# A change to a kernel

A Trainium2 kernel in raw Bass. Each change is traced through the code before it is run; then its result is given, and at the end why.

## The inputs

From the reference program:

~~~python
D_MODEL = 1024
BATCH = 1
SEQ = 512
DEPTH = 2
N_META = 16
N_A_LAYERS = DEPTH // 2
N_B_LAYERS = DEPTH - N_A_LAYERS
NORM_EPS = 1e-6
GDN_QK_HEADS = 8
GDN_V_HEADS = 16
GDN_DK = 128
GDN_DV = 128
GDN_CONV = 4
GDN_CHUNK = 64
GDN_QK_W = GDN_QK_HEADS * GDN_DK
GDN_V_W = GDN_V_HEADS * GDN_DV
GDN_CONV_W = 2 * GDN_QK_W + GDN_V_W
GDN_IN_W = GDN_CONV_W + GDN_V_W + 2 * GDN_V_HEADS
MLA_HEADS = 16
MLA_NOPE = 128
MLA_ROPE = 64
MLA_V = 128
MLA_Q_RANK = 256
MLA_KV_RANK = 128
MLA_QK = MLA_NOPE + MLA_ROPE
MLA_V_W = MLA_HEADS * MLA_V
MLA_IN_W = MLA_Q_RANK + MLA_V_W
ROPE_THETA = 10000.0
Q_BLOCK = 128
DEPTH_2 = 1
CTX_LEN = 256
GRID_W = 64
EPS = 1e-6
MIX_WIDTH = D_MODEL
GLA_WIDTH = MIX_WIDTH // 2
DIFF_WIDTH = MIX_WIDTH - GLA_WIDTH
GLA_HEADS = 4
GLA_DV = GLA_WIDTH // GLA_HEADS
GLA_DK = GLA_DV // 2
GLA_QK = GLA_HEADS * GLA_DK
GLA_GATE_RANK = 16
GLA_GATE_NORM = 16.0
GLA_CHUNK = 64
DIFF_HEADS = 4
DIFF_DV = DIFF_WIDTH // DIFF_HEADS
DIFF_DH = DIFF_DV // 2
def setup_inputs(seed=0):
    out = dict(first_inputs(seed))
    for name, value in second_inputs(seed + 1).items():
        if name != "x":
            out[name + "_2"] = value
    return out
def setup_inputs(seed=0):
    import zlib
    import numpy as np
    out = dict(_drawn_inputs(seed))
    spreads = {}
    factors = {'post_norm': 2.68,
     'gdn_out_norm': 2.867,
     'kv_norm': 4.585,
     'kv_latent_norm': 3.91,
     'mla_q_latent_norm': 8.0,
     'ctx_2': 2.813,
     'b_mod_2': 7.285,
     'norm1_g_2': 8.0,
     'gla_gate_up_2': 3.482,
     'gla_gate_bias_2': 8.0,
     'gla_norm_g_2': 8.0,
     'diff_q_norm_g_2': 8.0,
     'diff_k_norm_g_2': 8.0,
     'diff_lambda_q_2': 64.0,
     'diff_lambda_k_2': 8.0,
     'diff_norm_g_2': 64.0,
     'norm2_g_2': 8.0}
    for name, (base, spread) in spreads.items():
        noise = np.random.default_rng([zlib.crc32(name.encode()), seed]).standard_normal(out[name].shape)
        drawn = base * np.exp(spread * noise) if base else spread * noise
        out[name] = __import__('jax').numpy.asarray(drawn.astype(out[name].dtype))
    for name, factor in factors.items():
        out[name] = (out[name] * factor).astype(out[name].dtype)
    return out
~~~

## The kernel

This version passes the check below. Parts that the changes do not touch are left out, as marked.

~~~python
from contextlib import ExitStack
import concourse.bass as bass
import numpy as np
from concourse import mybir
F32 = mybir.dt.float32
ALU = mybir.AluOpType
ACT = mybir.ActivationFunctionType
AX = mybir.AxisListType
P = 128
D = 1024
KD = D // P
SEQ = 512
N_META = 16
L = SEQ + N_META
HALF = L // 2
C = 88
NCH = L // C
HC = NCH // 2
EPS = 1e-6
QK_HEADS, V_HEADS = 8, 16
# ... lines 21 to 23 left out
B32 = 32
MATS = 2 * NCH
MLA_HEADS = 16
# ... lines 27 to 37 left out
def _layout():
    at, out = 0, {}
    for name, n in (("ident", P), ("incl", C), ("strict", C), ("level", LEVELS * B32), ("level0t", B32), ("ident32", B32),
# ... lines 41 to 46 left out
def _tables():
    c = np.zeros((P, CONST_W), np.float32)
    def put(name, a):
        at, n = CONST[name]
# ... lines 51 to 55 left out
    lv = np.zeros((C, LEVELS, B32), np.float32)
    j = np.arange(B32)
    for l in range(LEVELS):
        b = (i % B32) >> l
        lv[:, l] = (b[:, None] % 2 == 1) & ((j >> l)[None, :] == b[:, None] - 1)
    put("level", lv)
    put("level0t", ((j % 2 == 1)[None, :] & (j[None, :] == (i % B32)[:, None] + 1)).astype(np.float32))
    put("ident32", (i[:, None] % B32 == j[None, :]).astype(np.float32))
# ... lines 64 to 114 left out
assert _at == P
GDN_SIDES = 240
REUSED = {
# ... lines 118 to 121 left out
    "dex": ("side_ev", GDN_SIDES), "gzero": ("t_d", 40), "mt_d": ("vn_d", 48),
    "lam_s": ("vk_d", 40), "dnx": ("st_d", 40), "drope": ("sqo_d", 0), "dmx": ("sq_d", 8), "da": ("gincl_d", 8),
    "osq": ("dmin_d", 40), "oss_d": ("qk_d", 8), "dmerge": ("nprep", 8), "gabs": ("attn_d", 8),
 "gde": ("invP", 48), "kdd_d": ("invT", 96), "snap_d": ("conv", 32),
# ... lines 126 to 131 left out
class Chain:
# ... lines 133 to 140 left out
    def leave(self, per):
        assert self.n == per, (self.n, per)
def two_blocks(nc, t):
    ctx = ExitStack()
    with ctx:
# ... lines 146 to 159 left out
        PS = ctx.enter_context(nc.psum_tensor("PS", [P, 8, 512], F32))
# ... lines 161 to 183 left out
        def halves(bank, rows=P):
            return PS[0:rows, bank:bank + 2, 0:HALF]
# ... lines 186 to 202 left out
        K_GC, K_EGN, K_BETA, K_KD, K_G = range(5)
# ... lines 204 to 208 left out
        egbn = scr[:, a + 4 * L:a + 6 * L].rearrange("p (h n) -> p h n", h=2)
        act6 = scr[:, a + 6 * L:a + 12 * L].rearrange("p (t n) -> p t n", t=6)
        a += 12 * L
        R = [scr[:, a + k * 2 * L:a + (k + 1) * 2 * L] for k in range(8)]
        qkb = [x.rearrange("p (t n) -> p t n", t=2) for x in (R[0], res[:, 0:2 * L])]
        DT = R[1][0:C]
        kkm, kqm = R[2][0:C, 0:L], R[2][0:C, L:2 * L]
        gincl = R[2][0:C]
        NT = R[3][0:C]
        AT = R[4][0:C]
        Ub = [R[5][0:C], res[0:C, 2 * L:4 * L]]
        TUc = R[6][0:C, 0:2 * MATS * B32].rearrange("p (w n) -> p w n", w=2)
        P6 = R[6][2 * B32:C, 0:MATS * 64]
        T64 = res[0:64, 4 * L:4 * L + MATS * 64]
        Pc = R[7][0:C, 0:MATS * B32]
        osqs = res[:, 6 * L:8 * L]
        egb = scr[:, a + 16 * L:a + 18 * L].rearrange("p (h n) -> p h n", h=2)
        knat = scr[0:C, a + 18 * L:a + 18 * L + NCH * P]
        a += 18 * L + NCH * P
        oraw = scr[:, a:a + 2 * L]
        r2 = scr[:, a + 2 * L:a + 4 * L]
        assert a + 4 * L <= SCR_N
# ... lines 231 to 235 left out
        hcb = [hn_all[0:C, KD * L + x:KD * L + x + 60].rearrange("p (k c h) -> p k c h", k=5, h=2) for x in (1536, 1620)]
# ... lines 237 to 240 left out
        ROWS = [slice(0, B32), slice(B32, 2 * B32), slice(2 * B32, C)]
        def blk(ap, m, r, q):
            return ap[r, m * C + q.start:m * C + q.stop]
        def blks(ap, r, q):
            return ap.rearrange("p (m n) -> p m n", m=MATS)[r, :, q]
        HAB = "ab"
        OUT_MEANS = ("ms0a", "ms0b", "ms1a", "ms1b")
# ... lines 248 to 280 stand in the diff
            s0 s1 s2 wm_in side_mm side_ev conv silu sq_d r_d gincl_d dperm dsc dtr dnsq
            dmin_d dt_d qk_d kk oss dnr lam_e nprep attn_d gscan invA invB invP invT ks_d t_d w_d vn_d vk_d ds_d
            st_d o_d oe_d sqo_d sso r2_d og_d act_chain dve_chain act_g dve_g go0 go1 go2 go3 gout
            gout_ev go_sq go_acc go_ms go_rstd gres mres act_chain2 dve_chain2 msq mms mrstd mhn md_in md_mm
# ... lines 285 to 289 left out
        s.update({n: s[old] for n, (old, _) in REUSED.items()})
        def up(name, n):
            return s[name], n + REUSED.get(name, (None, 0))[1] + (name in CREDITED)
# ... lines 293 to 311 left out
        def gemm_out_pe(pe, n, src, banks, early=None, late=None):
            def rows(m, ks):
                for k in ks:
                    for h, x in enumerate(banks):
# ... lines 316 to 333 left out
            for h, x in enumerate(banks):
                ins = nc.tensor.matmul(PS[:, 4 + h, 0:x.stop - x.start], const("mean_d"), gacc[:, x], start=True, stop=True)
            ins.then_inc(s[n + "o_ms"], 1)
        HALVES = (slice(0, HALF), slice(HALF, L))
# ... lines 338 to 410 left out
        assert SB_ + 32 <= KV0 and 26 * L <= KV0
# ... lines 412 to 425 left out
        PIECES = [(0, "z"), (0, "ka"), (0, "kb"), (0, "v0"), (0, "v1"), (0, "vm"), (0, "qn"), (0, "qr")]
        for h_ in range(1, MLA_HEADS):
            PIECES += [(h_, "z"), (h_, "qn"), (h_, "qr"), (h_, "ka"), (h_, "kb")]
            if h_ % 2 == 0:
                PIECES += [(h_, "v0"), (h_, "v1"), (h_, "vm")]
        def piece_no(h, kind):
            return PIECES.index((h, kind)) + 1
        def last_piece(h):
            return max(k for k, x in enumerate(PIECES) if x[0] == h) + 1
# ... lines 435 to 463 left out
        def mla_pe(pe):
            mm = nc.tensor.matmul
            for k in range(KD):
                pe.wait_ge(*up("msq", k + 1))
                for h in range(2):
                    ins = mm(PS[:, 6 + h, 0:HALF], const("mean_d"), sqm[:, k, h * HALF:(h + 1) * HALF],
# ... lines 470 to 472 left out
            for k in range(KD):
                f = dict(start=(k == 0), stop=(k == KD - 1))
                pe.wait_ge(*up("mhn", k + 1))
                for c in range(2):
                    for h in range(2):
                        ins = mm(PS[:, 2 * c + h, 0:HALF], wslot(0, 256)[:, k, c * P:(c + 1) * P],
                                 hkv[:, k, h * HALF:(h + 1) * HALF], **f)
# ... lines 480 to 489 left out
            for h in range(2):
                ins = mm(PS[:, 2 + h, 0:HALF], const("fold"), krt[:, h * HALF:(h + 1) * HALF], start=True, stop=True)
            ins.then_inc(s["krf"], 1)
            def piece(h, kind, part=None):
                p, j = divmod(h, 2)
                n = piece_no(h, kind)
                if kind == "z" and part != 1 and j == 0:
                    pe.wait_ge(*up("mh%d" % (p % 2), (p // 2 + 1) * MROW))
                if n > 1 and part != 1:
                    pe.wait_ge(*up("pev", n - 1))
                o = PS[:, 7, :]
                if kind == "z":
                    ks = range(KD) if part is None else range(4 * part, 4 * part + 4)
                    for k in ks:
                        ins = mm(o, wz_pair(p)[:, k, j * P:(j + 1) * P], hq[:, k, :], start=(k == 0), stop=(k == KD - 1))
                    if part == 0:
                        return
                elif kind in ("qn", "qr"):
# ... lines 508 to 510 left out
                elif kind in ("ka", "kb"):
                    x = slice(0, KEYS[1]) if kind == "ka" else slice(KEYS[1], L)
                    ins = mm(PS[:, 7, 0:x.stop - x.start], wkv_pair(p)[:, j, 0:P], ckv[:, x], start=True, stop=True)
                elif kind == "vm":
# ... lines 515 to 524 left out
            for h in range(2):
                mm(PS[:, h, 0:HALF], const("mean_128"), latsq0[:, h * HALF:(h + 1) * HALF], start=True, stop=True)
# ... lines 527 to 558 left out
            for n in range(MLA_HEADS):
                nxt = n + 1 < MLA_HEADS
# ... lines 561 to 594 left out
        def mla_act(act):
# ... lines 596 to 657 left out
            for n in range(MLA_HEADS):
                nxt = n + 1 < MLA_HEADS
# ... lines 660 to 797 left out
        IN_SLOTS = [(1536, 32, "down"), (256, 256, "gk"), (0, 256, "gq"), (512, 256, "gv"), (768, 256, "gv"),
# ... lines 799 to 802 left out
        for n_, (_, w_, kind_) in enumerate(IN_SLOTS):
# ... lines 804 to 811 left out
        def b2_sp(sp):
# ... lines 813 to 816 left out
            def in_slot(n):
                at, w, _ = IN_SLOTS[n]
# ... lines 819 to 1067 left out
        def b2_act(act):
# ... lines 1069 to 1138 left out
            for z in range(2):
# ... lines 1140 to 1142 left out
                last = cum[:, z, :, (P - 1 if z == 0 else 0)::P]
                A(gdec[:, z], last, ACT.Exp).then_inc(s["gdx"], 1)
# ... lines 1145 to 1183 left out
        def b2_dve(dve):
# ... lines 1185 to 1188 left out
            dve.wait_ge(*up("side_ev", SIDES))
# ... lines 1190 to 1214 left out
            for n, (x, _, w, _) in enumerate(tiles8):
# ... lines 1216 to 1260 left out
            link(V.scalar_tensor_tensor(out=Yf, in0=Yf, scalar=0.0, in1=Yt, op0=ALU.min, op1=ALU.subtract))
# ... lines 1262 to 1268 left out
            for z in range(2):
# ... lines 1270 to 1273 left out
                TT(kdd.rearrange("p k (c n) -> p k c n", n=P), cz[:, :, :, e:e + 1].broadcast_to([P, 2, 6, P]), cz,
                   ALU.subtract).then_inc(s["gde"], 1)
# ... lines 1276 to 1281 left out
                for n, c in enumerate(order):
# ... lines 1283 to 1294 left out
            def levels(z):
                for l in range(7):
# ... lines 1297 to 1302 left out
                    ref = ref.broadcast_to([P, 2, SEQ // (2 * b), b])
                    qi, ki = (1, 0) if z == 0 else (0, 1)
                    TT(E[:, :, :, qi, :], cx[:, :, :, qi, :], ref, ALU.subtract)
                    TT(E[:, :, :, ki, :], ref, cx[:, :, :, ki, :], ALU.subtract).then_inc(s["gexp_in"], 1)
# ... lines 1307 to 1351 left out
        def _(sp):
# ... lines 1353 to 1386 left out
            def used(name, n):
                sp.wait_ge(*up("side_mm", side_no(name, n)))
# ... lines 1389 to 1394 left out
            used("kb", 0)
# ... lines 1396 to 1398 left out
            for i in range(QK_HEADS):
                used("m0", i)
                mod_weights(i, 1)
                if i + 2 < QK_HEADS:
                    used("kb", i + 1)
                    qk_weights(i + 2)
                used("m1", i)
                mod_weights(i, 2)
                if i + 1 < QK_HEADS:
                    used("m2", i)
                    mod_weights(i + 1, 0)
                if i + 2 < QK_HEADS:
                    used("v1b", i + 1)
                    v_weights(i + 2)
                if i + 1 < QK_HEADS:
                    used("z1b", i)
                    z_weights(i + 1)
            gemm_out_sp(sp, "g", t["gdn_w_out"][0], up("side_mm", side_no("m2", QK_HEADS - 1)),
                        up("side_mm", side_no("z1b", QK_HEADS - 1)))
            sp.wait_ge(*up("h_out", 16))
            sp.wait_ge(*up("side_mm", SIDES))
# ... lines 1420 to 1423 left out
        def _(pe):
# ... lines 1425 to 1444 left out
            for k in range(KD):
                pe.wait_ge(*up("sq0_done", k + 1))
                for h in range(2):
                    ins = mm(PS[:, 6 + h, 0:HALF], const("mean_d"), sq0[:, k, h * HALF:(h + 1) * HALF],
# ... lines 1449 to 1451 left out
            for c in range(NCH):
# ... lines 1453 to 1455 left out
            ins.then_inc(s["ba_mm"], 1)
            pe.wait_ge(*up("ba_ev", 1))
            mm(PS[0:C, 0, 0:96], const("incl", C), GV[:, K_G * 96:K_G * 96 + 96], start=True, stop=True)
# ... lines 1459 to 1470 stand in the diff
                slot_, m, sem = {"q": (0, 0, "s0"), "k": (0, 1, "s0"), "v0": (1, 0, "s1"), "v1": (1, 1, "s1"),
                                 "z0": (2, 0, "s2"), "z1": (2, 1, "s2")}[name[:-1]]
                if ks[0] == 0:
                    if m == 0 and b == 0:
                        pe.wait_ge(*up(sem, (n + 1) * (32 if sem == "s0" else 16)))
                    begin(name, n)
                o = PS[:, side_bank(name, n), 0:HALF]
                for k in ks:
                    ins = mm(o, wslot(slot_, 256)[:, k, m * P:(m + 1) * P], hn[:, k, b * HALF:(b + 1) * HALF],
                             start=(k == 0), stop=(k == KD - 1))
                if ks[-1] == KD - 1:
                    ins.then_inc(s["side_mm"], 1)
            def gates(name, n):
                b = begin(name, n)
                x = 2 * int(name[1]) + HAB.index(name[2])
                pe.wait_ge(*up("gincl_d", n + 1))
                mm(PS[:, b, 0:HALF], ones[0:C, :], gincl[:, x * HALF:(x + 1) * HALF], start=True, stop=True)\
                    .then_inc(s["side_mm"], 1)
            def natural(name, n):
                b = begin(name, n)
                if name[0] == "v":
                    pe.wait_ge(*up("silu", 4 * n + 3 + int(name[1])))
                    src = act6[:, 2 + int(name[1]), :]
                else:
                    pe.wait_ge(*up("qk_d", n + 1))
                    src = qkb[n % 2][:, 1, :]
                for j in range(HC):
                    c = HC * HAB.index(name[-1]) + j
                    ins = nc.tensor.transpose(PS[0:C, b, j * P:(j + 1) * P], src[:, c * C:(c + 1) * C], ident)
                ins.then_inc(s["side_mm"], 1)
            def out_mean(name, n):
                b = begin(name, n)
                x = 2 * int(name[2]) + HAB.index(name[3])
                pe.wait_ge(*up("oe_d", 6 * n + 6))
                mm(PS[:, b, 0:HALF], const("mean_128"), osqs[:, x * HALF:(x + 1) * HALF], start=True, stop=True)\
# ... lines 1506 to 1514 left out
            def mod_columns(name, n):
                b = begin(name, n)
                pe.wait_ge(*up("side_ev", side_no("m2", n)))
# ... lines 1518 to 1520 left out
            def squares(w, n):
                if w == 0:
                    pe.wait_ge(*up("sq_d", n + 1))
                else:
                    pe.wait_ge(*up("rev", 2 * n + 1))
                for b in range(2):
                    ins = mm(PS[:, 4 + b, 0:HALF], ones, lrn[:, (2 * w + b) * HALF:(2 * w + b + 1) * HALF],
                             start=True, stop=True)
                ins.then_inc(s["rr"], 1)
            def products(w, n):
# ... lines 1531 to 1534 left out
                qk_ = qkb[n % 2]
                for c in range(NCH):
                    x = slice(c * C, (c + 1) * C)
                    ins = mm(PS[0:C, 4 + c // HC, (c % HC) * C:(c % HC + 1) * C], qk_[:, 1, x], qk_[:, 1 - w, x],
                             start=True, stop=True)
                ins.then_inc(s["kk"], 1)
            def level0(n):
                pe.wait_ge(*up("nprep", n + 1))
                for m in range(MATS):
                    for r in ROWS:
# ... lines 1545 to 1551 stand in the diff
                    mod_columns(name, n)
                elif name[0:2] == "ms":
# ... lines 1554 to 1563 stand in the diff
                Uc = TUc[:, 1].rearrange("p (m n) -> p m n", m=MATS)
                Pc_ = Pc.rearrange("p (m n) -> p m n", m=MATS)
                T64_ = T64.rearrange("p (m n) -> p m n", m=MATS)
                P6_ = P6.rearrange("p (m n) -> p m n", m=MATS)
                for l in range(1, LEVELS):
                    pe.wait_ge(*up("invT", i * 12 + l))
                    for m in range(MATS):
# ... lines 1571 to 1578 stand in the diff
                    for m in range(MATS):
                        x = slice(m * B32, (m + 1) * B32)
                        for r in ROWS:
                            mm(PS[r, 1, x], Uc[r, m, 0:r.stop - r.start], Pc_[r, m, :], start=True, stop=True)
# ... lines 1583 to 1619 stand in the diff
                todo = [(x, k) for x in scan_side(i) for k in range(KD)]
                def fill(j):
                    for (name, of), k in todo[len(todo) * j // 24:len(todo) * (j + 1) // 24]:
                        dense(name, of, range(k, k + 1))
# ... lines 1624 to 1631 stand in the diff
                        pe.wait_ge(*up("st_d", i * 5 + c))
                        mm(PS[0:C, 0, 0:256], qk_[:, 1, x], Sst[c % 2], start=True, stop=True).then_inc(s["ks_d"], 1)
                    fill(4 * c)
                    if c > 0:
                        pe.wait_ge(*up("t_d", i * 5 + c))
                    for h in range(2):
                        rhs = tbuf[:, h * P:(h + 1) * P] if c > 0 else vnat[:, h * 6 * P:h * 6 * P + P]
                        ins = mm(PS[0:C, 0, 256 + h * P:256 + (h + 1) * P], mat(U, 6 * h + c), rhs, start=True,
# ... lines 1640 to 1651 stand in the diff
                        o = PS[:, 2 + c % 2, h * C:(h + 1) * C]
                        if c > 0:
                            mm(o, Sst[c % 2][:, h * P:(h + 1) * P], egb[:, h, x], start=True, stop=False)
                        ins = mm(o, vnb[c % 2][:, h * P:(h + 1) * P], mat(AT, 6 * h + c), start=(c == 0), stop=True)
                    ins.then_inc(s["o_d"], 1)
                    fill(4 * c + 3)
                    if n < QK_HEADS:
                        if c == 0:
# ... lines 1660 to 1667 stand in the diff
            squares(1, 0)
            item("v1a", 0)
            item("v1b", 0)
            products(0, 0)
            products(1, 0)
            level0(0)
            for i in range(QK_HEADS):
                invert(i)
                scan(i)
            for name in OUT_MEANS:
                item(name, QK_HEADS - 1)
            pe.wait_ge(*up("oe_d", 6 * QK_HEADS))
            gemm_out_pe(pe, "g", og, HALVES, up("og_d", QK_HEADS - 1), up("og_d", QK_HEADS))
# ... lines 1681 to 1683 left out
        def _(act):
# ... lines 1685 to 1703 left out
            for n, name in enumerate(("c", "cctx")):
# ... lines 1705 to 1724 left out
            def ready(name, n):
                act.wait_ge(*up("side_mm", side_no(name, n)))
                return PS[:, side_bank(name, n), 0:HALF]
            def half(name):
                return HAB.index(name[-1])
            def raw(name, n):
                c = ("q", "k", "v0", "v1").index(name[:-1])
                b = half(name)
                src = ready(name, n)
                if n > 0 or c >= 2:
                    act.wait_ge(*up("conv", n * 4 + c - 1))
                    act.wait_ge(*up("silu", n * 4 + c - 1))
                tile = (n, n + 8, n * 2 + 16, n * 2 + 17)[c]
                A(acc[c % 2][:, b * HALF:(b + 1) * HALF], src, ACT.Copy, scale=CONV[:, 3, tile:tile + 1])
                A(pre[c % 2][:, 3 + b * HALF:3 + (b + 1) * HALF], src, ACT.Copy).then_inc(s["side_ev"], 1)
# ... lines 1740 to 1747 left out
            def zgate(name, n):
                src = ready(name, n)
                if name == "z0a":
                    act.wait_ge(*up("og_d", n))
                b = half(name)
                A(act6[:, 4 + int(name[1]), b * HALF:(b + 1) * HALF], src, ACT.Silu).then_inc(s["side_ev"], 1)
            def decay(name, n):
                src = ready(name, n)
                if n > 0:
                    act.wait_ge(*up("attn_d", n))
                b = half(name)
                A(egbn[:, int(name[1]), b * HALF:(b + 1) * HALF], src, ACT.Exp).then_inc(s["side_ev"], 1)
            def pair_decay(n):
                act.wait_ge(*up("dmin_d", n * 5 + 5))
                A(DT, DT, ACT.Exp).then_inc(s["dt_d"], 1)
# ... lines 1763 to 1769 left out
            def natural(name, n):
                ready(name, n)
                at = HC * P * half(name)
                o = knat[:, at:at + HC * P] if name[0] == "k" else vnat[:, 6 * P * int(name[1]) + at:6 * P * int(name[1]) + at + HC * P]
                A(o, PS[0:C, side_bank(name, n), 0:HC * P], ACT.Copy).then_inc(s["side_ev"], 1)
            def out_log(name, n):
                src = ready(name, n)
                x = 2 * int(name[2]) + half(name)
                A(r2[:, x * HALF:(x + 1) * HALF], src, ACT.Ln, bias=eps).then_inc(s["side_ev"], 1)
            def out_rstd(n):
                act.wait_ge(*up("side_ev", side_no("ms1b", n)))
                A(r2, r2, ACT.Exp, scale=-0.5).then_inc(s["r2_d"], 1)
            def mod_row(name, n):
                ready(name, n)
                j = int(name[1])
                A(modrow[:, 256 * j:256 * j + 256], PS[:, side_bank(name, n), 0:256], ACT.Copy).then_inc(s["side_ev"], 1)
            def mod_cols(n):
                ready("mt", n)
                A(mod[:, n * 12:n * 12 + 12], PS[:, side_bank("mt", n), 0:12], ACT.Copy).then_inc(s["side_ev"], 1)
# ... lines 1789 to 1793 left out
                x = slice(c * C, (c + 1) * C)
                A(oraw.rearrange("p (h n) -> p h n", h=2)[:, :, x], src, ACT.Copy)
                A(osqs.rearrange("p (h n) -> p h n", h=2)[:, :, x], src, ACT.Square).then_inc(s["oe_d"], 1)
# ... lines 1797 to 1833 stand in the diff
                if n < QK_HEADS:
                    norm_log(0, n)
                    if i == 0:
                        act.wait_ge(*up("h_out", 16))
                    output(0, i)
                    raw("v0b", n)
                    norm_log(1, n)
                    norm_exp(n)
                    raw("v1a", n)
                    output(1, i)
                    raw("v1b", n)
                    output(2, i)
                    silu(2, n)
                    zgate("z0a", i)
# ... lines 1848 to 1854 left out
                else:
                    for c in range(NCH):
# ... lines 1857 to 1860 left out
            for name in ("qa", "qb", "ka", "kb"):
                raw(name, 0)
            silu(0, 0)
            raw("v0a", 0)
            decay("g0a", 0)
            decay("g0b", 0)
            silu(1, 0)
            square(0)
            raw("v0b", 0)
            decay("g1a", 0)
            decay("g1b", 0)
# ... lines 1872 to 1874 left out
            raw("v1a", 0)
            raw("v1b", 0)
# ... lines 1877 to 1879 left out
            for i in range(QK_HEADS):
                invert(i)
                scan(i)
            for name in OUT_MEANS:
                out_log(name, QK_HEADS - 1)
            out_rstd(QK_HEADS - 1)
# ... lines 1886 to 1889 left out
        def _(dve):
# ... lines 1891 to 1907 left out
            dve_link(V.tensor_tensor(g3[1], ba[:, :, 16:32], dtb.rearrange("p (o h) -> p o h", o=1)
                                     .broadcast_to([C, NCH, 16]), ALU.add))
# ... lines 1910 to 1916 left out
            V.tensor_tensor(GVk[:, K_G], g3[1], nega.rearrange("p (o h) -> p o h", o=1).broadcast_to([C, NCH, 16]),
# ... lines 1918 to 1920 left out
            V.tensor_tensor(gx[5], PS[0:C, 1, 0:96], GV[:, 0:96], ALU.subtract).then_inc(s["dve_g"], 1)
# ... lines 1922 to 1927 left out
            def convolve(c, n):
                tile = (n, n + 8, n * 2 + 16, n * 2 + 17)[c]
                dve.wait_ge(*up("side_ev", side_no(("qb", "kb", "v0b", "v1b")[c], n)))
                for j in range(3):
                    ins = V.scalar_tensor_tensor(out=acc[c % 2], in0=pre[c % 2][:, j:j + L], scalar=CONV[:, j, tile:tile + 1],
                                                 in1=acc[c % 2], op0=ALU.mult, op1=ALU.add)
                    if j < 2:
                        dve_link(ins)
                    else:
                        ins.then_inc(s["conv"], 1)
# ... lines 1938 to 1940 left out
            rep = lambda ap: ap.rearrange("p (o n) -> p o n", o=1).broadcast_to([C, 2, L])
            def chunk_gates(n):
                hc = hcb[n % 2]
                dve_link(V.tensor_copy(hc[:, :, :, :], GVk[:, :, :, 2 * n:2 * n + 2]))
                V.tensor_tensor(gincl.rearrange("p (h c n) -> p h c n", h=2, n=C),
# ... lines 1946 to 1963 stand in the diff
            def pair_mask(w, n):
                dve.wait_ge(*up("kk", 2 * n + w + 1))
                V.tensor_tensor(b3((kkm, kqm)[w]), PS[0:C, 4:6, 0:HALF].rearrange("p b (c n) -> p b c n", n=C),
                                const(("strict", "incl")[w], C).rearrange("p (a b n) -> p a b n", a=1, b=1)
                                .broadcast_to([C, 2, HC, C]), ALU.mult).then_inc(s["km_d"], 1)
            def pair_matrix(n):
                dve.wait_ge(*up("dt_d", n + 1))
                dve.wait_ge(*up("km_d", 2 * n + 1))
                dve_link(V.tensor_tensor(h2(NT), h2(DT), rep(kkm), ALU.mult))
                n4 = NT.rearrange("p (h c n) -> p h c n", h=2, n=C)
                V.tensor_tensor(n4, n4, hcb[n % 2][:, K_BETA].rearrange("p c (h o) -> p h c o", o=1)
                                .broadcast_to([C, 2, NCH, C]), ALU.mult).then_inc(s["nprep"], 1)
            ident32 = const("ident32", C).rearrange("p (o n) -> p o n", o=1).broadcast_to([C, MATS, B32])
            c12 = lambda ap: ap.rearrange("p (m n) -> p m n", n=B32)
            def start_inverse(n):
                dve.wait_ge(*up("nprep", n + 1))
                for r in ROWS:
                    w = r.stop - r.start
                    ins = V.tensor_tensor(c12(TUc[:, 1])[r, :, 0:w], blks(NT, r, r),
                                          CT[r, CONST["level0t"][0]:CONST["level0t"][0] + w]
                                          .rearrange("p (o n) -> p o n", o=1).broadcast_to([w, MATS, w]), ALU.mult)
                dve_link(ins)
                V.tensor_tensor(c12(TUc[:, 1]), ident32, c12(TUc[:, 1]), ALU.subtract)
                dve.wait_ge(*up("invA", n * 7 + 1))
                dve_link(V.tensor_tensor(c12(Pc), c12(PS[0:C, 4, 0:MATS * B32]), level(0), ALU.mult))
                V.tensor_tensor(c12(TUc[:, 0]), ident32, c12(Pc), ALU.subtract).then_inc(s["invT"], 1)
            def level(l):
                return const("level", C)[:, l * B32:(l + 1) * B32].rearrange("p (o n) -> p o n", o=1)\
                    .broadcast_to([C, MATS, B32])
            def pairs(n, l):
                dve.wait_ge(*up("invA", n * 7 + l + 1))
                V.tensor_tensor(c12(Pc), c12(PS[0:C, 0, 0:MATS * B32]), level(l), ALU.mult).then_inc(s["invP"], 1)
# ... lines 1996 to 2002 stand in the diff
                dve.wait_ge(*up("r2_d", n + 1))
                dve_link(V.scalar_tensor_tensor(out=oraw, in0=oraw, scalar=col("gdnout"), in1=r2, op0=ALU.mult,
                                                op1=ALU.mult))
            def out_gate(n):
                dve.wait_ge(*up("side_ev", side_no("z1b", n)))
                V.tensor_tensor(og[:, 2 * n:2 * n + 2, :], h2(oraw), act6[:, 4:6, :], ALU.mult).then_inc(s["og_d"], 1)
            def invert(i):
                n = i + 1
                nxt = n < QK_HEADS
                U = Ub[i % 2]
                for l in range(1, LEVELS):
# ... lines 2014 to 2048 stand in the diff
                if i > 0:
                    out_gate(i - 1)
                dve.wait_ge(*up("invB", i * 6 + 6))
                V.tensor_copy(blks(U, slice(0, 64), c), PS[0:64, 2, 0:MATS * 24].rearrange("p (m n) -> p m n", m=MATS))\
                    .then_inc(s["invT"], 1)
            def scan(i):
                n = i + 1
                nxt = n < QK_HEADS
                hc = hcb[i % 2]
                for c in range(NCH):
# ... lines 2059 to 2067 left out
                    for o, kind, done in ((vkb, K_KD, "vk_d"), (vnb[c % 2], K_BETA, "vn_d")):
                        if kind == K_KD and c == NCH - 1:
                            continue
                        V.tensor_tensor(h2(o), h2(PS[0:C, 0, 256:512]),
                                        hc[:, kind, c, :].rearrange("p (h o) -> p h o", o=1).broadcast_to([C, 2, P]),
                                        ALU.mult).then_inc(s[done], 1)
                    if c < NCH - 1:
# ... lines 2075 to 2085 left out
                    if nxt:
                        if c == 1:
                            normalise(n)
                        if c == 2:
                            convolve(2, n)
                        if c == 3:
                            pair_mask(0, n)
                            convolve(3, n)
# ... lines 2094 to 2096 left out
                if nxt:
                    start_inverse(n)
            V.memset(Ub[0], 0.0)
            V.memset(TUc, 0.0)
# ... lines 2101 to 2108 stand in the diff
            pair_mask(1, 0)
            pair_matrix(0)
            start_inverse(0)
            convolve(3, 0)
            dve.wait_ge(*up("h_out", 16))
            V.memset(T64, 0.0)
            V.memset(Ub[1], 0.0)
            for i in range(QK_HEADS):
                invert(i)
                scan(i)
            out_scale(QK_HEADS - 1)
            out_gate(QK_HEADS - 1)
# ... lines 2121 to 2142 left out
~~~

## The check

Each version is built for the chip and then run in the instruction-level simulator with its race detector on. The run must end, and the outputs must be finite and agree with the reference within bounds. A version can fail by a data race, a semaphore race, a deadlock, NaN or inf, wrong values, a read of memory that it has not written, or a refusal by the build. The simulator fills memory that was never written with NaN and refuses most reads of bytes that still belong to an earlier tile. The race detector takes semaphore waits and drains, with what follows from them, as order. Queue order serves between TensorE's matmuls and transposes, except in the row-tile case below; on another engine it does not order a compute instruction's write after an earlier compute instruction's read, whatever the distance. It also counts as data races, when nothing orders them, two engines on one PSUM bank and 32-partition quadrant, reads included; two matmuls from different row tiles of one tiling mode into one bank and quadrant; and two Pool instructions in which different Q7 cores both read or both write the same 16 partitions, the cores being counted from each operand's start partition. A wait on an engine's compute instruction covers its earlier compute instructions. Most reads of SBUF or PSUM bytes last written under another tensor's name are refused, padding included.

## Change 1, to the kernel above

~~~diff
--- before.py
+++ after.py
@@ -248,33 +248,55 @@
         SCAN_SIDE = ("v0b", "v1a", "v1b", "z0a", "z0b", "z1a", "z1b")
         LAST_SIDE = ("z0b", "z1a", "z1b")
         def beside(i, l, part):
-            own, following, out = {
-                (1, 0): (("m0",), ("qa",), ()), (1, 1): ((), ("qb",), ()),
-                (2, 0): ((), ("ka",), ()), (2, 1): ((), ("kb",), ()),
-                (3, 0): (("m1",), (), OUT_MEANS), (3, 1): (("v0na", "v0nb"), ("g0a", "g0b"), ()),
-                (4, 0): (("v1na", "v1nb"), ("g1a", "g1b"), ()), (4, 1): (("kna", "knb"), (), ()),
-                (5, 0): ((), (), ()), (5, 1): ((), (), ()),
-                (6, 0): (("m2",), (), ()), (6, 1): (("mt",), (), ())}[l, part]
-            return [(x, i - 1) for x in out if i > 0] + [(x, i + 1) for x in following if i + 1 < QK_HEADS] + \
-                   [(x, i) for x in own]
-        def tail(i):
-            return ("v0a", i + 1) if i + 1 < QK_HEADS else ("z0a", i)
+            nxt = i + 1 < QK_HEADS
+            q = lambda name, a, b: [(name, i + 1, a, b)] if nxt else []
+            v0 = lambda a, b: [("v0a", i + 1, a, b)] if nxt else [("z0a", i, a, b)]
+            g = lambda name: [(name, i + 1, 0, 1)] if nxt else []
+            own = lambda name: [(name, i, 0, 1)]
+            out = lambda name: [(name, i - 1, 0, 1)] if i > 0 else []
+            return {(1, 0): q("qa", 0, 4) + own("v0na"), (1, 1): q("qa", 4, 8) + own("m0") + own("v0nb"),
+                    (2, 0): q("qb", 0, 4) + out("ms0a") + own("v1na"), (2, 1): q("qb", 4, 8) + out("ms0b") + own("v1nb"),
+                    (3, 0): q("ka", 0, 4) + g("g0a") + out("ms1a"), (3, 1): q("ka", 4, 8) + g("g0b") + out("ms1b") + own("m1"),
+                    (4, 0): q("kb", 0, 4) + g("g1a") + own("kna"), (4, 1): q("kb", 4, 8) + g("g1b") + own("knb"),
+                    (5, 0): v0(0, 2), (5, 1): v0(2, 4) + own("m2"), (6, 0): v0(4, 8), (6, 1): own("mt")}[l, part]
         def scan_side(i):
             if i + 1 == QK_HEADS:
                 return [(x, i) for x in LAST_SIDE]
             return [(x, i if x[0] == "z" else i + 1) for x in SCAN_SIDE]
+        DENSE = tuple(x + y for x in ("q", "k", "v0", "v1", "z0", "z1") for y in HAB)
         SIDE = [(x, 0) for x in ("qa", "qb", "ka", "kb", "v0a", "g0a", "g0b", "v0b", "g1a", "g1b", "v1a", "v1b")]
+        SMALL0 = len(SIDE)
         for i_ in range(QK_HEADS):
-            for l_ in range(1, 5):
-                SIDE += beside(i_, l_, 0) + beside(i_, l_, 1)
-            SIDE += [tail(i_)] + beside(i_, 6, 0) + beside(i_, 6, 1) + scan_side(i_)
+            for l_ in range(1, 7):
+                for part_ in range(2):
+                    SIDE += [(x, n_) for x, n_, _, b_ in beside(i_, l_, part_) if b_ == (KD if x in DENSE else 1)]
+            SIDE += scan_side(i_)
         SIDE += [(x, QK_HEADS - 1) for x in OUT_MEANS]
         SIDES = len(SIDE)
-        assert SIDES == GDN_SIDES, SIDES
+        assert SIDES == GDN_SIDES
+        NUMBER = {x: k + 1 for k, x in enumerate(SIDE)}
+        BANK = {}
+        dense_, small_ = 0, 0
+        for k_, x_ in enumerate(SIDE):
+            if k_ < SMALL0 or x_[0] in DENSE or x_[0] in OUT_MEANS and x_[1] == QK_HEADS - 1:
+                BANK[x_] = 6 + dense_ % 2
+                dense_ += 1
+            elif x_[0] == "m2":
+                BANK[x_] = 5
+            elif x_[0] == "mt":
+                BANK[x_], small_ = 3, 1
+            else:
+                BANK[x_] = 3 + small_ % 3
+                small_ += 1
         def side_no(name, n):
-            return SIDE.index((name, n)) + 1
+            return NUMBER[name, n]
         def side_bank(name, n):
-            return 6 + side_no(name, n) % 2
+            return BANK[name, n]
+        def before(name, n):
+            k = side_no(name, n) - 2
+            while k >= 0 and BANK[SIDE[k]] != BANK[name, n]:
+                k -= 1
+            return SIDE[k] if k >= 0 else None
         def gate_no(name, n):
             return 5 * n + 2 * int(name[1]) + HAB.index(name[2]) + 1
         names = """const_in vec_in x_in vec_tr vec_ev x_tr x_ev c_act sq0_done ms0 rstd0 hn0 ba_mm ba_ev gate_gc
@@ -1459,12 +1481,11 @@
             mm(PS[0:C, 1, 0:96], ones[0:C, 0:C], GV[:, K_G * 96:K_G * 96 + 96], start=True, stop=True)\
                 .then_inc(s["gate_gc"], 1)
             def begin(name, n):
-                k = side_no(name, n)
-                if k > 2:
-                    pe.wait_ge(*up("side_ev", k - 2))
-                    before, m = SIDE[k - 3]
-                    if before[0] == "g":
-                        pe.wait_ge(*up("dmin_d", gate_no(before, m)))
+                last = before(name, n)
+                if last:
+                    pe.wait_ge(*up("side_ev", side_no(*last)))
+                    if last[0][0] == "g":
+                        pe.wait_ge(*up("dmin_d", gate_no(*last)))
                 return side_bank(name, n)
             def dense(name, n, ks=range(KD)):
                 b = HAB.index(name[-1])
@@ -1545,7 +1566,7 @@
                         ins = mm(PS[r, 4, m * B32:(m + 1) * B32], blk(NT, m, r, r), ident[r, r.start:r.start + B32],
                                  start=True, stop=True)
                 ins.then_inc(s["invA"], 1)
-            def item(name, n):
+            def item(name, n, ka=0, kb=KD):
                 if name[0] == "g":
                     gates(name, n)
                 elif name == "mt":
@@ -1554,10 +1575,10 @@
                     out_mean(name, n)
                 elif name[0] == "m":
                     modulate(name, n)
-                elif name[1:-1] == "n" or name[2:-1] == "n":
+                elif name in DENSE:
+                    dense(name, n, range(ka, kb))
+                else:
                     natural(name, n)
-                else:
-                    dense(name, n)
             def invert(i):
                 U = Ub[i % 2]
                 Tc = TUc[:, 0].rearrange("p (m n) -> p m n", m=MATS)
@@ -1571,8 +1592,8 @@
                         for r in ROWS:
                             ins = mm(PS[r, 0, m * B32:(m + 1) * B32], blk(NT, m, r, r), Tc[r, m, :], start=True, stop=True)
                     ins.then_inc(s["invA"], 1)
-                    for name, n in beside(i, l, 0):
-                        item(name, n)
+                    for name, n, ka, kb in beside(i, l, 0):
+                        item(name, n, ka, kb)
                     pe.wait_ge(*up("invP", i * 6 + l))
                     if l == 1 and i > 0:
                         pe.wait_ge(*up("oe_d", 6 * i))
@@ -1583,37 +1604,39 @@
                         for r in ROWS:
                             ins = mm(PS[r, 2, x], Pc_[r, m, 0:r.stop - r.start], Uc[r, m, :], start=True, stop=True)
                     ins.then_inc(s["invB"], 1)
-                    for name, n in beside(i, l, 1):
-                        item(name, n)
+                    for name, n, ka, kb in beside(i, l, 1):
+                        item(name, n, ka, kb)
                 a, b, c = ROWS
-                name, n = tail(i)
                 pe.wait_ge(*up("invT", i * 12 + 5))
                 for m in range(MATS):
-                    ins = mm(PS[b, 3, m * B32:(m + 1) * B32], blk(NT, m, a, b), T64_[a, m, a], start=True, stop=True)
+                    ins = mm(PS[b, 0, m * B32:(m + 1) * B32], blk(NT, m, a, b), T64_[a, m, a], start=True, stop=True)
                 ins.then_inc(s["invA"], 1)
-                dense(name, n, range(0, 3))
+                for name, n, ka, kb in beside(i, 5, 0):
+                    item(name, n, ka, kb)
+                pe.wait_ge(*up("side_ev", side_no("knb", i)))
+                pe.wait_ge(*up("dmin_d", 5 * min(i + 2, QK_HEADS) - 1))
                 pe.wait_ge(*up("invT", i * 12 + 6))
                 pe.wait_ge(*up("invP", i * 6 + 5))
                 for m in range(MATS):
                     x = slice(m * B32, (m + 1) * B32)
-                    mm(PS[b, 4, x], blk(U, m, b, b), Pc_[b, m, :], start=True, stop=True)
-                    ins = mm(PS[a, 5, x], Pc_[b, m, :], blk(U, m, b, b), start=True, stop=True)
+                    mm(PS[b, 3, x], blk(U, m, b, b), Pc_[b, m, :], start=True, stop=True)
+                    ins = mm(PS[a, 4, x], Pc_[b, m, :], blk(U, m, b, b), start=True, stop=True)
                 ins.then_inc(s["invB"], 1)
-                dense(name, n, range(3, 6))
+                for name, n, ka, kb in beside(i, 5, 1):
+                    item(name, n, ka, kb)
                 pe.wait_ge(*up("invT", i * 12 + 10))
                 for m in range(MATS):
                     ins = mm(PS[c, m // 6, m % 6 * 64:m % 6 * 64 + 64], blk(NT, m, slice(0, 64), c), T64_[:, m, :],
                              start=True, stop=True)
                 ins.then_inc(s["invA"], 1)
-                dense(name, n, range(6, 8))
-                for name, n in beside(i, 6, 0):
-                    item(name, n)
+                for name, n, ka, kb in beside(i, 6, 0):
+                    item(name, n, ka, kb)
                 pe.wait_ge(*up("invP", i * 6 + 6))
                 for m in range(MATS):
                     ins = mm(PS[0:64, 2, m * 24:(m + 1) * 24], P6_[:, m, :], blk(U, m, c, c), start=True, stop=True)
                 ins.then_inc(s["invB"], 1)
-                for name, n in beside(i, 6, 1):
-                    item(name, n)
+                for name, n, ka, kb in beside(i, 6, 1):
+                    item(name, n, ka, kb)
             def scan(i):
                 n = i + 1
                 qk_, U = qkb[i % 2], Ub[i % 2]
@@ -1624,8 +1647,6 @@
                 pe.wait_ge(*up("invT", i * 12 + 12))
                 pe.wait_ge(*up("side_ev", side_no("knb", i)))
                 pe.wait_ge(*up("attn_d", i + 1))
-                if n < QK_HEADS:
-                    squares(0, n)
                 for c in range(NCH):
                     x = slice(c * C, (c + 1) * C)
                     if c > 0:
@@ -1640,12 +1661,19 @@
                                  stop=True)
                     ins.then_inc(s["w_d"], 1)
                     fill(4 * c + 1)
+                    if n < QK_HEADS:
+                        if c == 0:
+                            squares(0, n)
+                        if c == NCH - 1:
+                            level0(n)
                     if c < NCH - 1:
                         pe.wait_ge(*up("vk_d", i * 5 + c + 1))
                         mm(PS[:, 1, 0:256], knat[:, c * P:(c + 1) * P], vkb, start=True, stop=True)\
                             .then_inc(s["ds_d"], 1)
                     fill(4 * c + 2)
                     pe.wait_ge(*up("vn_d", i * 6 + c + 1))
+                    if c == 1:
+                        pe.wait_ge(*up("side_ev", side_no("mt", i)))
                     if c >= 2:
                         pe.wait_ge(*up("oe_d", i * 6 + c - 1))
                     for h in range(2):
@@ -1660,8 +1688,6 @@
                             squares(1, n)
                         if c in (2, 3):
                             products(c - 2, n)
-                if n < QK_HEADS:
-                    level0(n)
             for name in ("qa", "qb", "ka", "kb", "v0a", "g0a", "g0b", "v0b", "g1a", "g1b"):
                 item(name, 0)
             squares(0, 0)
@@ -1797,37 +1823,48 @@
             def invert(i):
                 n = i + 1
                 nxt = n < QK_HEADS
+                def means(*names):
+                    if i > 0:
+                        for name in names:
+                            out_log(name, i - 1)
+                natural("v0na", i)
                 if nxt:
                     raw("qa", n)
                 mod_row("m0", i)
+                natural("v0nb", i)
+                means("ms0a")
+                natural("v1na", i)
                 if nxt:
                     raw("qb", n)
-                    raw("ka", n)
-                    raw("kb", n)
-                if i > 0:
-                    for name in OUT_MEANS:
-                        out_log(name, i - 1)
-                    out_rstd(i - 1)
-                mod_row("m1", i)
+                means("ms0b")
+                natural("v1nb", i)
                 if nxt:
                     decay("g0a", n)
+                means("ms1a")
+                if nxt:
+                    raw("ka", n)
                     decay("g0b", n)
-                natural("v0na", i)
-                natural("v0nb", i)
+                means("ms1b")
+                mod_row("m1", i)
+                if i > 0:
+                    out_rstd(i - 1)
                 if nxt:
                     decay("g1a", n)
+                natural("kna", i)
+                if nxt:
+                    raw("kb", n)
                     decay("g1b", n)
-                for name in ("v1na", "v1nb", "kna", "knb"):
-                    natural(name, i)
+                natural("knb", i)
                 if nxt:
                     pair_decay(n)
                     silu(0, n)
+                mod_row("m2", i)
+                if nxt:
                     silu(1, n)
                     square(n)
                     raw("v0a", n)
                 else:
                     zgate("z0a", i)
-                mod_row("m2", i)
                 mod_cols(i)
             def scan(i):
                 n = i + 1
@@ -1946,18 +1983,17 @@
                                 const("incl", C).rearrange("p (a b n) -> p a b n", a=1, b=1).broadcast_to([C, 2, NCH, C]),
                                 hc[:, K_G].rearrange("p c (h o) -> p h c o", o=1).broadcast_to([C, 2, NCH, C]),
                                 ALU.mult).then_inc(s["gincl_d"], 1)
-            def exponent(h, n):
-                for b in range(2):
-                    name = "g%d%s" % (h, HAB[b])
-                    dve.wait_ge(*up("side_ev", side_no(name, n)))
-                    at = h * L + b * HALF
-                    V.tensor_tensor(DT[:, at:at + HALF].rearrange("p (c n) -> p c n", n=C),
-                                    PS[0:C, side_bank(name, n), 0:HALF].rearrange("p (c n) -> p c n", n=C),
-                                    hcb[n % 2][:, K_GC, HC * b:HC * b + HC, h:h + 1].broadcast_to([C, HC, C]), ALU.subtract)\
-                        .then_inc(s["dmin_d"], 1)
-                if h == 1:
-                    dve.wait_ge(*up("dmin_d", n * 5 + 4))
-                    V.tensor_scalar(DT, DT, 0.0, None, ALU.min).then_inc(s["dmin_d"], 1)
+            def exponent(name, n):
+                h, b = int(name[1]), HAB.index(name[2])
+                dve.wait_ge(*up("side_ev", side_no(name, n)))
+                at = h * L + b * HALF
+                V.tensor_tensor(DT[:, at:at + HALF].rearrange("p (c n) -> p c n", n=C),
+                                PS[0:C, side_bank(name, n), 0:HALF].rearrange("p (c n) -> p c n", n=C),
+                                hcb[n % 2][:, K_GC, HC * b:HC * b + HC, h:h + 1].broadcast_to([C, HC, C]), ALU.subtract)\
+                    .then_inc(s["dmin_d"], 1)
+            def bounded(n):
+                dve.wait_ge(*up("dmin_d", n * 5 + 4))
+                V.tensor_scalar(DT, DT, 0.0, None, ALU.min).then_inc(s["dmin_d"], 1)
             def normalise(n):
                 dve.wait_ge(*up("r_d", n + 1))
                 V.tensor_tensor(qkb[n % 2], act6[:, 0:2, :], h2(lrn), ALU.mult).then_inc(s["qk_d"], 1)
@@ -1996,7 +2032,8 @@
             def output_decays(n):
                 dve_link(V.tensor_copy(gl, egbn.rearrange("p h (c n) -> p (h c) n", n=C)[:, :, C - 1]))
                 for h in range(2):
-                    ins = V.tensor_tensor(egb[:, h, :], egbn[:, h, :], qkb[n % 2][:, 0, :], ALU.mult)
+                    V.tensor_tensor(egb[:, h, :], egbn[:, h, :], qkb[n % 2][:, 0, :], ALU.mult)
+            def attention_decays(n):
                 dve.wait_ge(*up("km_d", 2 * n + 2))
                 V.tensor_tensor(h2(AT), h2(DT), rep(kqm), ALU.mult).then_inc(s["attn_d"], 1)
             def out_scale(n):
@@ -2014,35 +2051,45 @@
                     pairs(i, l)
                     if l == 1:
                         output_decays(i)
-                        if nxt:
-                            dve.wait_ge(*up("attn_d", i + 1))
-                            chunk_gates(n)
+                    if l == 2:
+                        attention_decays(i)
                     if l == 3 and nxt:
-                        convolve(1, n)
+                        exponent("g0a", n)
                     if l == 4 and nxt:
-                        exponent(1, n)
+                        exponent("g1a", n)
+                    if l == 4 and i > 0:
+                        out_scale(i - 1)
                     dve.wait_ge(*up("invB", i * 6 + l))
                     if l < LEVELS - 1:
                         V.tensor_tensor(TUc, TUc, PS[0:C, 1:3, 0:MATS * B32], ALU.subtract).then_inc(s["invT"], 1)
                     if nxt:
                         if l == 2:
+                            dve.wait_ge(*up("attn_d", i + 1))
+                            chunk_gates(n)
+                        if l == 3:
+                            exponent("g0b", n)
                             convolve(0, n)
-                        if l == 3:
-                            exponent(0, n)
                 a, b, c = ROWS
-                for w, r in ((0, a), (1, b), (0, b), (1, a), (1, c)):
+                def diagonal(w, r):
                     k = r.stop - r.start
                     o = T64.rearrange("p (m n) -> p m n", m=MATS)[r, :, r] if w == 0 else blks(U, r, r)
                     V.tensor_tensor(o, c12(TUc[:, w])[r, :, 0:k], c12(PS[0:C, 1 + w, 0:MATS * B32])[r, :, 0:k],
                                     ALU.subtract).then_inc(s["invT"], 1)
+                for w, r in ((0, a), (1, b), (0, b)):
+                    diagonal(w, r)
                 dve.wait_ge(*up("invA", i * 7 + 6))
-                V.tensor_scalar(Pc[b, :], PS[b, 3, 0:MATS * B32], -1.0, None, ALU.mult).then_inc(s["invP"], 1)
+                V.tensor_scalar(Pc[b, :], PS[b, 0, 0:MATS * B32], -1.0, None, ALU.mult).then_inc(s["invP"], 1)
+                for w, r in ((1, a), (1, c)):
+                    diagonal(w, r)
+                if nxt:
+                    exponent("g1b", n)
                 dve.wait_ge(*up("invB", i * 6 + 5))
-                V.tensor_copy(T64.rearrange("p (m n) -> p m n", m=MATS)[b, :, a], c12(PS[b, 4, 0:MATS * B32]))\
+                V.tensor_copy(T64.rearrange("p (m n) -> p m n", m=MATS)[b, :, a], c12(PS[b, 3, 0:MATS * B32]))\
                     .then_inc(s["invT"], 1)
-                V.tensor_copy(blks(U, a, b), c12(PS[a, 5, 0:MATS * B32])).then_inc(s["invT"], 1)
-                if i > 0:
-                    out_scale(i - 1)
+                V.tensor_copy(blks(U, a, b), c12(PS[a, 4, 0:MATS * B32])).then_inc(s["invT"], 1)
+                if nxt:
+                    bounded(n)
+                    convolve(1, n)
                 dve.wait_ge(*up("invA", i * 7 + 7))
                 V.tensor_scalar(P6.rearrange("p (b n) -> p b n", b=2), PS[c, 0:2, 0:MATS * B32], -1.0, None, ALU.mult)\
                     .then_inc(s["invP"], 1)
@@ -2101,8 +2148,9 @@
             chunk_gates(0)
             convolve(0, 0)
             convolve(1, 0)
-            exponent(0, 0)
-            exponent(1, 0)
+            for name in ("g0a", "g0b", "g1a", "g1b"):
+                exponent(name, 0)
+            bounded(0)
             normalise(0)
             convolve(2, 0)
             pair_mask(0, 0)
~~~

### Trace

1. Hunks in order.
- `beside` now returns (name, head, ka, kb); `tail` is gone; `SIDE` is built from completed items; `BANK`, `NUMBER` and `before` are new. Dense items use banks 6/7, small ones 3/4/5, `m2` 5, `mt` 3.
- `begin` waits for the previous user of the same bank.
- `item` gains k ranges. PE `invert` stage 5 moves from banks 3, 4, 5 to 0, 3, 4, with two new waits.
- PE `scan`: `squares(0, n)` moves to c=0, `level0(n)` to c=5; new wait on `mt` at c=1.
- ACT `invert` is reordered.
- DVE: `exponent` is split per half, `bounded` is split off, `attention_decays` moves to l=2, `chunk_gates` to the end of l=2, `convolve(0)` to l=3, `convolve(1)` to stage 6, `out_scale` to l=4; diagonals are split around the `Pc` write.

2. Does the count still give 240? A middle head has 23 items in `invert` and 7 in `scan`, 30. Head 0 lacks four `ms`: 26. Head 7 has 15 + 3 = 18. 12 + 26 + 6·30 + 18 + 4 = 240, so the assert holds.

3. Do PE completion order and ACT evacuation order agree with `SIDE`? Middle head on PE: v0na; qa, m0, v0nb; ms0a, v1na; qb, ms0b, v1nb; g0a, ms1a; ka, g0b, ms1b, m1; g1a, kna; kb, g1b, knb; m2; v0a; mt. ACT reads: v0na, qa, m0, v0nb, ms0a, v1na, qb, ms0b, v1nb, g0a, ms1a, ka, g0b, ms1b, m1, g1a, kna, kb, g1b, knb, m2, v0a, mt. Identical. Head 7: both end knb, m2, z0a, mt. Partial entries such as `q("qa", 0, 4)` are dropped by `b_ == (KD if x in DENSE else 1)`, matching `if ks[-1] == KD - 1`.

4. Banks. Head 0: v0na 3, m0 4, v0nb 5, v1na 3, v1nb 4, g0a 5, g0b 3, m1 4, g1a 5, kna 3, g1b 4, knb 5. `mt` resets `small_` to 1, so middle heads run v0na 4, m0 5, v0nb 3, ms0a 4, v1na 5, ms0b 3, v1nb 4, g0a 5, ms1a 3, g0b 4, ms1b 5, m1 3, g1a 4, kna 5, g1b 3, knb 4, m2 5, mt 3. Head 7: kna 5, knb 3. Heads 0 to 6 each add 12 dense items, so qa is always in 6. A split dense group has its bank alone: only dense items (and the first and last lists) take 6/7. The Trainium skill says a `first_mm` clears bits over the bank; no other matmul enters 6/7 between the halves.

5. Small banks against users outside `SIDE`. Bank 4 holds `level0(n)` until `start_inverse` reads it; v0na (bank 4) follows the l=1 wait `up("invT", i * 12 + l)`, incremented after that read. That also covers `pair_mask` reads of 4 and 5. Bank 3 holds the c=5 output of the last scan; is v0nb in bank 3 ordered after ACT's read? It is in (1,1), after `pe.wait_ge(*up("oe_d", 6 * i))`. v0na in (1,0) is in bank 3 only for head 0, which has no scan before.

6. Stage 5. Bank 0 rows b: DVE's read in `pairs(i, 4)` is covered by the l=4 wait on `invP`, which also orders the earlier row-b-tile matmuls against this row-a-tile one. Bank 3 rows b and bank 4 rows a: readers of small items are ACT, covered by `side_no("knb", i)`, and DVE exponents, covered by `5 * min(i + 2, QK_HEADS) - 1`. For i=0 that is 9, head 1's fourth exponent; for i=7 it is 39 of 40, already met. `invT` +5 is diagonal (0,a), +6 is (1,b), 7 to 9 the rest, 10 the bank 3 copy, 11 the bank 4 copy: order is kept. `mt` in bank 3 follows the `invT` +10 wait. Bank 4 is next written by `squares`, after `invT` +12.

7. P6 shares rows 64 to 87 of `R[6]` with TUc, and diagonal (1,c) reads TUc later than before. P6 is written after `invA` +7, which PE issues after `invT` +10, past (1,c) at +9. Ordered.

8. Scan. `squares(0, n)` in 4/5 at c=0: `sq_d` comes from ACT's `square(n)`, after `mod_row("m2", i)`, so bank 5 is free. Output c=1 enters bank 3: the new wait on `mt` closes it. `level0(n)` before the c=5 output: it waits `nprep`; the lines placing `pair_matrix` in the DVE scan (2094 to 2096) are left out. Its inputs `kk` are issued at c=2 and c=3, and w_d for c=5 is already issued, so DVE needs nothing later from PE on the printed lines.

9. DVE reuse. `DT` is read by `attention_decays(i)` and overwritten by `exponent("g0a", n)`. `dve.wait_ge(*up("attn_d", i + 1))` stands before `chunk_gates(n)`, between them; it also covers `kqm`, aliased by `gincl`. ACT's `decay` overwrites `egbn` after the same count, which covers the earlier `output_decays`. PE reads `egb` after `attn_d`. `r2`: `out_log(i-1)` follows the previous head's `pair_decay`, which waited for `bounded`, after `out_scale(i-2)`. `vnat`: v0na is copied earlier, but its transpose follows `invT` +1, after the previous DVE scan.

10. Cycles? PE (3,0) g0a waits `gincl_d`, issued at the end of DVE l=2, needing only `invB` 2. DVE at l=3 waits g0a's evacuation before `invB` 3; PE issues g0a before `invB` 3. PE knb in bank 4 waits g1a's exponent, done by DVE before its `invB` 4 wait. PE's stage 5 wait for g1b: DVE reaches it after `invA` 6, already issued; ACT reaches knb before `pair_decay`. `pair_decay` waits `bounded`, which needs `invB` 5; PE issues that without m2's evacuation. ACT `silu(1)` needs `convolve(1)`, after `bounded` and kb. `mt` waits m2's evacuation, after `silu(0)` whose convolution ended at l=3. No cycle.

11. Convolution order remains 0, 1, 2, 3; `raw("v0a")` waits count 4n+1, given at l=3. SP: m1(i) now precedes kb(i+1), and m2's weights are sent after both, while m2 is in (5,1), after kb in (4,1). The waits are still satisfiable.

12. Prologue: first items swap 6 and 7, with each same-bank predecessor still two items back; g0a/g0b are followed by v0b/g1a, whose `begin` waits the right `gate_no`. v1na at (2,0) needs silu(3), which `invert` never issues, so it precedes it in ACT order; the printed lines show no other place.

13. No fault found. The riskiest access is stage 5 writing banks 3 and 4 after DVE's exponent reads; the line with `5 * min(i + 2, QK_HEADS) - 1` together with the knb wait closes it. The remaining doubt is in left-out lines. The forecast is a pass.

Verdict before the run: it passes the check (chance of passing: 85 in 100).

### Result

The version passed the check. It also gave the right result on a Trainium2 chip.

## Why change 1 passed

A near version failed with a data race:

~~~text
PsumBankConflict: PSUM bank conflict (core 0): PE WRITE(PS) and the earlier Activation READ(PS) both use PSUM bank 3, partitions 0-31, and nothing orders them: the earlier instruction is Activation instruction #485 and engine PE is only synchronized with Activation instructions through #483.
Prior Instruction I-11553 : ACT Activation wait:S[side_mm]>=233 out=[dt.float32@mod_set+84:[[96, 128], [1, 12]]] in=[dt.float32@PS_set+1536:[[4096, 128], [1, 12]], 0, 1, 0] func=ActivationFunctionType.Copy  update:S[side_ev]++1
[cut]
~~~

From that version to this one:

~~~diff
--- before.py
+++ after.py
@@ -1673,4 +1673,6 @@
                     fill(4 * c + 2)
                     pe.wait_ge(*up("vn_d", i * 6 + c + 1))
+                    if c == 1:
+                        pe.wait_ge(*up("side_ev", side_no("mt", i)))
                     if c >= 2:
                         pe.wait_ge(*up("oe_d", i * 6 + c - 1))
~~~

The place that could most easily have broken is bank 3 at the first trips of `scan`. `BANK[x_], small_ = 3, 1` puts every `mt` in bank 3. It is the last item of PE `invert`, and ACT `mod_cols` copies `PS[:, side_bank("mt", n), 0:12]` late. At c = 1 the output goes to `PS[:, 2 + c % 2, ...]`, also bank 3. The `oe_d` wait starts only at `if c >= 2`.

The added line, `pe.wait_ge(*up("side_ev", side_no("mt", i)))` under `if c == 1`, orders the two.

The near version differs only in lacking it. Its message names a PE write of bank 3 against Activation #485, a 12-column copy into `mod` that waits `side_mm` >= 233. By `SIDE`, 12 + 26 + 6·30 + 15 = 233 is `mt` of head 7. PE was synchronised only through #483; ACT then runs `mod_row("m2", i)`, `zgate("z0a", i)`, `mod_cols(i)`, so #483 is likely `m2`, awaited in `mod_columns`. The PE instruction is not named; it is likely the c = 1 output matmul. Which wait ordered heads 0 to 6 there is not settled by printed lines.

The deciding rule, from the check and the PSUM skill page: two engines on one bank and quadrant must be ordered. On trn2 such a collision can raise an error or corrupt data; the near version on a chip: not run.

The trace in hindsight. The forecast was right. Step 8 decided it: "Output c=1 enters bank 3: the new wait on `mt` closes it" is exactly the line that the near version lacks. Recounted, steps 2 to 12 hold: 240 items, the bank lists for heads 0, middle and 7, 9 and 39 for `dmin_d`, `invT` +5 to +12. Step 8 rested partly on left-out lines for the place of `pair_matrix`, and step 12 on printed lines only for the place of `silu(3)`; the pass settles both doubts. Step 13 ranked the stage 5 writes as riskiest; they were closed correctly by the `knb` and `dmin_d` waits in step 6.

To carry over. When side items are moved into PSUM banks that a later phase also writes, find the last reader of each bank and the wait that orders the phase's first write after it, checking the last head, where optional items and their waits drop out.
